# A change to a kernel

A Trainium2 kernel in raw Bass. Each change is traced through the code before it is run; then its result is given, and at the end why.

## The inputs

From the reference program:

~~~python
D_MODEL = 2048
BATCH = 1
SEQ = 256
DEPTH = 2
HEAD_DIM = 128
N_MIX_HEADS = D_MODEL // HEAD_DIM
A_HEADS = N_MIX_HEADS // 4
B_HEADS = (N_MIX_HEADS - A_HEADS) // 2
C_HEADS = N_MIX_HEADS - A_HEADS - B_HEADS
C_KV_HEADS = 2
A_KEY_DIM = 128
A_CHUNK = 16
DILATED_PATTERNS = ((128, 1), (512, 4), (2048, 16))
C_WINDOW = 128
BLOCK = 128
ROPE_THETA = 500000.0
ROPE_DIM = HEAD_DIM // 4
D_FF = 5632
CONV_WIDTH = 3
LN_EPS = 1e-5
ALPHA = (2 * DEPTH) ** 0.25
BETA = (8 * DEPTH) ** -0.25
A_KEY_WIDTH = A_HEADS * A_KEY_DIM
A_WIDTH = A_HEADS * HEAD_DIM
B_WIDTH = B_HEADS * HEAD_DIM
C_WIDTH = C_HEADS * HEAD_DIM
C_KV_WIDTH = C_KV_HEADS * HEAD_DIM
MIX_WIDTH = A_WIDTH + B_WIDTH + C_WIDTH
PROJ_SIZES = (A_KEY_WIDTH, A_KEY_WIDTH, A_WIDTH, A_WIDTH,
              B_WIDTH, B_WIDTH, B_WIDTH,
              C_WIDTH, C_KV_WIDTH, C_KV_WIDTH)
VALUE_BLOCKS = (2, 6, 9)
IN_WIDTH = sum(PROJ_SIZES)
kernel_name = "hybrid_hgrn2_dilated_swa_sink_convffn"
def setup_inputs(seed: int = 0) -> dict:
    key = jax.random.key(seed)
    ks = jax.random.split(key, 24)
    f32 = jnp.float32
    x = jax.random.normal(ks[0], (BATCH, SEQ, D_MODEL), f32)
    blocks = []
    for j, size in enumerate(PROJ_SIZES):
        w = jax.random.normal(ks[1 + j], (DEPTH, D_MODEL, size), f32) * D_MODEL ** -0.5
        if j in VALUE_BLOCKS:
            w = w * BETA
        blocks.append(w)
    w_in = jnp.concatenate(blocks, axis=-1)
    lb_logits = jax.random.normal(ks[11], (DEPTH, A_KEY_WIDTH), f32)
    a_norm_w = 1.0 + 0.02 * jax.random.normal(ks[12], (DEPTH, HEAD_DIM), f32)
    c_sinks = jax.random.normal(ks[13], (DEPTH, C_HEADS), f32)
    w_out = jax.random.normal(ks[14], (DEPTH, MIX_WIDTH, D_MODEL), f32) * (MIX_WIDTH ** -0.5) * BETA
    ln1_g = 1.0 + 0.02 * jax.random.normal(ks[15], (DEPTH, D_MODEL), f32)
    ln1_b = 0.02 * jax.random.normal(ks[16], (DEPTH, D_MODEL), f32)
    w_gate = jax.random.normal(ks[17], (DEPTH, D_MODEL, D_FF), f32) * D_MODEL ** -0.5
    w_up = jax.random.normal(ks[18], (DEPTH, D_MODEL, D_FF), f32) * (D_MODEL ** -0.5) * BETA
    conv_w = jax.random.normal(ks[19], (DEPTH, CONV_WIDTH, D_FF), f32) * CONV_WIDTH ** -0.5
    conv_b = 0.02 * jax.random.normal(ks[20], (DEPTH, D_FF), f32)
    w_down = jax.random.normal(ks[21], (DEPTH, D_FF, D_MODEL), f32) * (D_FF ** -0.5) * BETA
    ln2_g = 1.0 + 0.02 * jax.random.normal(ks[22], (DEPTH, D_MODEL), f32)
    ln2_b = 0.02 * jax.random.normal(ks[23], (DEPTH, D_MODEL), f32)
    return {"x": x, "w_in": w_in, "lb_logits": lb_logits, "a_norm_w": a_norm_w, "c_sinks": c_sinks,
            "w_out": w_out, "ln1_g": ln1_g, "ln1_b": ln1_b, "w_gate": w_gate, "w_up": w_up,
            "conv_w": conv_w, "conv_b": conv_b, "w_down": w_down, "ln2_g": ln2_g, "ln2_b": ln2_b}
def setup_inputs(seed=0):
    import zlib
    import numpy as np
    out = dict(_drawn_inputs(seed))
    spreads = {}
    factors = {'lb_logits': 5.882, 'a_norm_w': 23.48, 'c_sinks': 31.86, 'conv_b': 8.0}
    for name, (base, spread) in spreads.items():
        noise = np.random.default_rng([zlib.crc32(name.encode()), seed]).standard_normal(out[name].shape)
        drawn = base * np.exp(spread * noise) if base else spread * noise
        out[name] = __import__('jax').numpy.asarray(drawn.astype(out[name].dtype))
    for name, factor in factors.items():
        out[name] = (out[name] * factor).astype(out[name].dtype)
    return out
~~~

## The kernel

This version passes the check below. Parts that the changes do not touch are left out, as marked.

~~~python
import itertools
import math
from contextlib import ExitStack
import concourse.bass as bass
import numpy as np
from concourse import mybir
D_MODEL, SEQ, DEPTH, HEAD, D_FF, TAPS = 2048, 256, 2, 128, 5632, 3
A_HEADS, B_HEADS, C_HEADS, C_KV = 4, 6, 6, 2
PATTERNS, C_WINDOW = ((128, 1), (512, 4), (2048, 16)), 128
IN_WIDTH = (4 * A_HEADS + 3 * B_HEADS + C_HEADS + 2 * C_KV) * HEAD
ROPE_THETA, ROPE = 500000.0, HEAD // 4
EPS = 1e-5
ALPHA = (2 * DEPTH) ** 0.25
SCALE = HEAD ** -0.5
NEG = -1e30
P = 128
TT = SEQ // P
KT = D_MODEL // P
FT = D_FF // P
CW = 512
GK = 2
GC = KT // GK
GD = FT // GK
RING = 6
NC_IN, NC_OUT, NC_FF = IN_WIDTH // CW, D_MODEL // CW, D_FF // CW
BASE_OUT = NC_IN * GC
OUT_SETS_AT = (96, 99, 102)
OUT_SETS = len(OUT_SETS_AT)
OUT_STEP = (94, *OUT_SETS_AT[1:])
OUT_FORM_STEP = (62, 68, 74)
OUT_LENGTHS = (GC, GC - OUT_SETS, GC - OUT_SETS, GC)
OUT_STARTS = [BASE_OUT + sum(OUT_LENGTHS[:c]) for c in range(NC_OUT)]
# ... lines 33 to 39 stand in the diff
HALF_GROUPS = [2 * (GD - len(a)) for a in SETS_AT]
DOWN = sum(HALF_GROUPS)
DOWN_ENDS = [HALF_GROUPS[0] // 2, HALF_GROUPS[0], HALF_GROUPS[0] + HALF_GROUPS[1] // 2, DOWN]
PREPARED = len(SETS_AT[0])
FORM_STEP = [a - 1 for a in SET_AFTER]
SUM_STEP = SET_AFTER
LOW_STEP = [a + 1 - half for (half, i), a in zip(SETS, SET_AFTER)]
PRODUCTS = ("A12", "S4", "A11", "S3", "S1", "S2", "A22")
FACTORS = ("B21", "B22", "B11", "T3", "T1", "T2", "T4")
PER_SET = len(FACTORS)
SLOT = {"T1": 0, "B11": 1, "B12": 2, "T3": 2, "B21": 3, "B22": 4, "T2": 5, "T4": 6}
RUNS = ((3, 5), (0, 3), (5, 7))
RUN_OF = [next(r for r, (lo, hi) in enumerate(RUNS) if lo <= SLOT[name] < hi) for name in FACTORS]
LAST_READ = (4, 2)
TARGET = (0, 2, 4, 7, 5, 6, 1)
GROUPS = BASE_DOWN + DOWN
def down_group(n):
    c = next(c for c in range(NC_OUT) if n < DOWN_ENDS[c])
    first = (0, *DOWN_ENDS)[c]
    return c, n - first, n - first + len(SETS_AT[c // 2])
def ring_slot(layer, n):
    return (layer * GROUPS + n) % RING
def ring_fill(layer, n):
    return (layer * GROUPS + n) // RING + 1
LAG = 3
SKEW = 5
X_PIECES = (14, 16, 18, 20)
WARM = 2
# ... lines 68 to 103 left out
MIX_ORDER = [2, 3, 4, 5, 6, 7, 0, 1]
def out_group(p):
    c = next(c for c in range(NC_OUT) if p < OUT_ENDS[c])
    j = p - OUT_STARTS[c]
    return c, j, MIX_ORDER[j + GC - OUT_LENGTHS[c]]
# ... lines 109 to 121 left out
for n in range(GC):
    WHEN["mixsplit", n] = BASE_OUT - 4 + n + (n >= GC - 2)
# ... lines 124 to 148 left out
def bank_uses():
    uses = [[("xturn", 0)] for _ in range(8)]
    for p in range(BASE_FFN):
        if p < BASE_OUT and p % GC == 0:
# ... lines 153 to 160 left out
        for kind, k in STEPS.get(p, ()):
            banks = {"turn": None, "level": (6, 7) if k == 0 else (6 + k % 2,), "score": (6 + k % 2,),
                     "flip": (4,), "value": (5,), "hout": (6, 7), "mirror": (7,), "hturn": (4, 5)}.get(kind, ())
            if kind == "turn":
                banks = [4 + pair for pair in turned_pairs(ORDER[k])]
            for b in banks:
                uses[b].append((kind, k))
    uses[spare_bank(0)].append(("half", 0))
    for b in range(8):
        uses[b].append(("xturn", 1))
    for c in range(NC_OUT):
        for b in in_banks(c):
            uses[b].append(("down", c))
    for half in range(2):
        for b in (4, 5, 6, 7):
            uses[b].append(("prod", half))
    uses[spare_bank(1)].append(("half", 1))
    return uses
USES = bank_uses()
FULL = [[u for u in bank if u[0] not in ("proj", "out", "down", "half", "prod", "oprod")] for bank in USES]
PAR_LN = (2 * KT, 0)
PAR_CONV = 4 * KT
PAR_COLS = 4 * KT + (TAPS + 1) * FT
ACT_LINKS, FFN_LINKS = 8, 8 * NC_FF
LB_AT = GC + 1
PIECES = TT * NC_OUT
AFFINE_AT = GC + 1
# ... lines 188 to 194 stand in the diff
def program(nc, x, x_t, w_in, lb_t, a_norm_w, c_sinks, w_out, ln1_g, ln1_b, w_gate, w_up, par_t,
            w_down, ln2_g, ln2_b, c_ident, c_flip, c_bias, c_level, c_rope, out):
    F32, F32R, U8 = mybir.dt.float32, mybir.dt.float32r, mybir.dt.uint8
    ACT, ALU, AX = mybir.ActivationFunctionType, mybir.AluOpType, mybir.AxisListType
    ctx = ExitStack()
    with ctx:
        def sb(name, shape, dt=F32):
            return ctx.enter_context(nc.sbuf_tensor(name, shape, dt))
        def sem(name):
            return ctx.enter_context(nc.semaphore(name))
        raw_at = (nc.sbuf_base + 31) // 32 * 32
        raw = sb("raw", [P, RING, GK, CW])
        wlo = nc.alloc_sbuf_tensor_at("wlo", [P, RING, GK, CW], F32R, offset=raw_at)
        whi = sb("whi", [P, RING, GK, CW], F32R)
        xT_at = (nc.sbuf_base + 31) // 32 * 32
        xT = sb("xT", [P, KT, 2, SEQ], F32R)
        sraw = nc.alloc_sbuf_tensor_at("sraw", [P, 7, CW], F32, offset=xT_at)
        slo = nc.alloc_sbuf_tensor_at("slo", [P, 7, CW], F32R, offset=xT_at)
        shi = nc.alloc_sbuf_tensor_at("shi", [P, 7, CW], F32R, offset=xT_at + 7 * CW * 4)
        hsum = nc.alloc_sbuf_tensor_at("hsum", [P, GK, SEQ], F32, offset=xT_at + 14 * CW * 4)
        hform = nc.alloc_sbuf_tensor_at("hform", [P, 4, P], F32, offset=xT_at + 15 * CW * 4)
        xres = sb("xres", [P, TT, D_MODEL])
        mix_at = (nc.sbuf_base + 31) // 32 * 32
        mix = sb("mix", [P, KT, SEQ])
        forms = nc.alloc_sbuf_tensor_at("forms", [P, KT, 2, P], F32R, offset=mix_at)
        flat = mix[:, :, :].rearrange("p k s -> p (k s)")
        lnb2 = flat.rearrange("p (a d) -> p a d", a=2)
# ... lines 222 to 271 left out
        oraw = nc.alloc_sbuf_tensor_at("oraw", [P, 7, CW], F32, offset=out_at)
# ... lines 273 to 286 left out
        keys = (slice(0, P), slice(P, 3 * P))
        ps = ctx.enter_context(nc.psum_tensor("ps", [P, 8, CW], F32))
        raw_in = [sem(f"raw_in{s}") for s in range(RING)]
        hi_done, lo_done, pe_used = sem("hi_done"), sem("lo_done"), sem("pe_used")
        psum_full = [sem(f"psum_full{b}") for b in range(8)]
        psum_free = [sem(f"psum_free{b}") for b in range(8)]
        x_in, xres_in = [sem(f"x_in{b}") for b in range(GC)], sem("xres_in")
        const_in, rope_in, lb_in = sem("const_in"), sem("rope_in"), sem("lb_in")
        masks_in, params_in, small_in = sem("masks_in"), sem("params_in"), sem("small_in")
        ln1_in, ln2_in = sem("ln1_in"), sem("ln2_in")
        spare_set, warm_set = sem("spare_set"), sem("warm_set")
        half_in, half_hi, half_lo = sem("half_in"), sem("half_hi"), sem("half_lo")
        half_x_in, first_xhi, first_x = sem("half_x_in"), sem("first_xhi"), sem("first_x")
        lb_max, lb_exp = sem("lb_max"), sem("lb_exp")
        xhi_done, x_ready, natural = sem("xhi_done"), sem("x_ready"), sem("natural")
        scaled = sem("scaled")
        aff_half, half_xhi, half_x = sem("aff_half"), sem("half_xhi"), sem("half_x")
        rope_done, f_ready, qk_ready = sem("rope_done"), sem("f_ready"), sem("qk_ready")
        max_done, exp_done, prob_done = sem("max_done"), sem("exp_done"), sem("prob_done")
        ovar_done, ostd_done, gate_done, o_gated = (sem("ovar_done"), sem("ostd_done"), sem("gate_done"),
                                                    sem("o_gated"))
        ln_var, ln_std, ln_done = sem("ln_var"), sem("ln_std"), sem("ln_done")
        half_done, conv_done, silu_done = sem("half_done"), sem("conv_done"), sem("silu_done")
        h_full, h_hi, h_done = sem("h_full"), sem("h_hi"), sem("h_done")
        act_link, dve_link, pool_link, ffn_link = (sem("act_link"), sem("dve_link"), sem("pool_link"),
                                                   sem("ffn_link"))
        taps_done, centred = sem("taps_done"), [sem(f"centred{t}") for t in range(TT)]
# ... lines 314 to 324 stand in the diff
        fin_done, out_done, first_rows = sem("fin_done"), sem("out_done"), sem("first_rows")
        CREDIT = RING
        def wait_full(eng, layer, bank, use):
            eng.wait_ge(psum_full[bank], layer * len(FULL[bank]) + (FULL[bank].index(use) + 1))
        def wait_free(pe, layer, bank, use):
            pe.wait_ge(psum_free[bank], layer * len(USES[bank]) + (USES[bank].index(use) + 1))
        def wait_read(eng, layer, bank, use):
            eng.wait_ge(psum_free[bank], layer * len(USES[bank]) + (USES[bank].index(use) + 2))
        def wait_groups(eng, layer, n):
            eng.wait_ge(pe_used, layer * GROUPS + (n + CREDIT))
        def naturals(layer, which):
            return PIECES * (2 * layer + which)
        def carry_wait(eng, n):
            if eng is nc.vector:
                eng.memset(spare[:, n:n + 1], 0.0)
            else:
                eng.tensor_tensor(spare[:, n:n + 1], spare[:, 0:1], spare[:, 0:1], ALU.add)
        class Link:
            def __init__(self, eng, semaphore):
                self.eng, self.sem, self.base, self.n = eng, semaphore, 0, 0
            def __call__(self, ins):
                self.n += 1
                ins.then_inc(self.sem, 1)
                self.eng.wait_ge(self.sem, self.base + self.n)
        def set_count(layer, k):
            return layer * len(SETS) + k + 1
        def pair_count(layer, pair):
            return layer * PREPARED + pair + 1
        def third_form(pair):
            if pair < len(SETS_AT[1]):
# ... lines 355 to 367 left out
        def oset_count(layer, k):
            return layer * OUT_SETS + k + 1
        def out_operand(k, name):
# ... lines 371 to 373 left out
            return xT[:, GK * MIX_ORDER[k] + kk, :, t * P:(t + 1) * P]
# ... lines 375 to 378 left out
        def _(sp):
            def load(w, layer, moving, n, row, col):
                s = ring_slot(layer, moving + n)
                wait_groups(sp, layer, moving + n + 1 - RING)
                if row == 0:
                    sp.sem_inc(first_rows, 1)
                src = w[bass.ds(layer, 1), row * P:(row + GK) * P, bass.ds(col, CW)]
                sp.dma_start(raw[:, s, :, :], src.rearrange("l (k p) n -> p (l k) n", p=P)).then_inc(raw_in[s], 16)
            for layer in range(DEPTH):
                for i, chunk in enumerate(ORDER[:2]):
                    for j in range(GC):
                        if layer == 0 and i == 0 and j == 0:
                            sp.dma_start(raw[:, 0, 0, :], w_in[0, 0:P, chunk * CW:(chunk + 1) * CW])\
                                .then_inc(half_in, 16)
                            sp.dma_start(raw[:, 0, 1, :], w_in[0, P:2 * P, chunk * CW:(chunk + 1) * CW])\
                                .then_inc(raw_in[0], 16)
                            continue
                        if layer == 0 and i == 0 and AHEAD <= j < RING:
                            sp.wait_ge(raw_in[j - AHEAD], 16)
                        if layer == 0 and i == 0:
                            sp.dma_start(mix[:, GK * j:GK * (j + 1), :], x_t[j * GK * P:(j + 1) * GK * P, :].rearrange(
                                "(k p) s -> p k s", p=P)).then_inc(x_in[j], 16)
                        load(w_in, layer, 0, i * GC + j, j * GK, chunk * CW)
                for chunk in range(4, NC_IN - 2):
                    for j in range(GC):
                        load(w_in, layer, chunk * GC, j - 2 * GC, j * GK, chunk * CW)
                for i in range(NC_IN - 4, NC_IN):
                    for j in range(GC):
                        load(w_in, layer, 0, i * GC + j, j * GK, ORDER[i] * CW)
                for p in range(BASE_OUT, BASE_FFN):
                    c, _, pair = out_group(p)
# ... lines 410 to 423 stand in the diff
                            load(w, layer, c * (2 * GC), BASE_FFN + half * GC + j, j * GK, c * CW)
                for n in range(DOWN):
                    c, _, pair = down_group(n)
                    load(w_down, layer, 0, BASE_DOWN + n, pair * GK, c * CW)
                    if n - RING in SET_LOAD:
                        k = SET_LOAD.index(n - RING)
# ... lines 430 to 442 stand in the diff
                    if c == POOL_PIECE:
                        sp.wait_ge(pool_fin, t + 1)
                    else:
                        sp.wait_ge(fin_done, POOL_PIECE * t + c + 1)
                    sp.dma_start(rows[t, :, c * CW:(c + 1) * CW], xres[:, t, c * CW:(c + 1) * CW])\
                        .then_inc(out_done, 16)
            sp.wait_ge(out_done, 16 * TT * NC_OUT)
        @block.gpsimd
        def _(pool):
            link = Link(pool, pool_link)
            pool.memset(spare[:, 0:1], 0.0)
            pool.memset(eps[:, :], EPS)
            pool.memset(sinks[:, 0:B_HEADS], NEG).then_inc(spare_set, 1)
            pool.wait_ge(spare_set, 1)
            pool.wait_ge(x_ready, GC - 1)
            pool.dma_start(lbw[:, 0, :, :], lb_t[:, :, :]).then_inc(lb_in, 16)
            pool.dma_start(ident[:, :], c_ident[:, :]).then_inc(const_in, 16)
            def row(a, layer):
                return a[layer:layer + 1, :]
            def affine_op(layer, n):
                wait_groups(pool, layer, BASE_FFN + AFFINE_AT + 2 * n)
                if n == 0:
                    for b in range(8):
                        wait_full(pool, layer, b, ("xturn", 1))
                    pool.wait_ge(ln1_in, layer * 32 + 32)
                c, t, a = n // (2 * TT), n // 2 % TT, n % 2
                cols = slice(c * CW, (c + 1) * CW)
# ... lines 470 to 474 left out
            def constants(layer):
# ... lines 476 to 479 left out
                pool.dma_start(anorm[:, :], row(a_norm_w, layer).broadcast_to([P, HEAD])).then_inc(small_in, 16)
                pool.dma_start(sinks[:, B_HEADS:N_HEADS], row(c_sinks, layer).broadcast_to([P, C_HEADS]))\
                    .then_inc(small_in, 16)
            for layer in range(DEPTH):
# ... lines 484 to 559 left out
                pool.dma_start(lnb1[:, 0, :], row(ln1_g, layer).broadcast_to([P, D_MODEL])).then_inc(ln1_in, 16)
                pool.dma_start(lnb1[:, 1, :], row(ln1_b, layer).broadcast_to([P, D_MODEL])).then_inc(ln1_in, 16)
# ... lines 562 to 564 left out
                pool.wait_ge(set_used, PER_SET * set_count(layer, len(SETS) - 1))
                carry_wait(pool, 3)
                pool.dma_start(lnb2[:, 0, :], row(ln2_g, layer).broadcast_to([P, D_MODEL])).then_inc(ln2_in, 16)
                pool.dma_start(lnb2[:, 1, :], row(ln2_b, layer).broadcast_to([P, D_MODEL])).then_inc(ln2_in, 16)
# ... lines 569 to 575 left out
        def _(act):
# ... lines 577 to 618 left out
                            split_hi(layer, 0, BASE_FFN + n)
                        elif t == 1 - (n < LAG - 1) and layer + 1 < DEPTH:
                            split_hi(layer + 1, 0, n)
                    if layer * 2 + which == 2 * DEPTH - 1:
                        act.wait_ge(ln_scale, 2 * DEPTH + t)
                        cols = slice(POOL_PIECE * CW, (POOL_PIECE + 1) * CW)
                        act.activation(xres[:, t, cols], xres[:, t, cols], ACT.Identity, scale=lns[:, 2, t:t + 1],
                                       bias=lns[:, 0, t:t + 1]).then_inc(z_done, 1)
            def gain_or_bias(layer, n):
                a, c = divmod(n, POOL_PIECE)
                bank = (GAIN_BANKS, BIAS_BANKS)[a][c]
                if n == 0:
                    act.wait_ge(ln2_in, 32 * DEPTH)
                    act.wait_ge(h_full, layer * PAIRS + PAIRS)
                wait_read(act, layer, bank, ("down", 2) if bank < 4 else ("prod", 1))
                act.activation(ps[:, bank, :], lnb2[:, a, c * CW:(c + 1) * CW], ACT.Copy).then_inc(gb_ready, 1)
            def low_sum(layer, c, half, q):
                wait_groups(act, layer, c * (2 * GC) + (BASE_FFN + (half + 1) * GC))
                b = 4 * half + 2 * q
                act.activation(fsum[:, q, :, :], ps[:, b:b + 2, SEQ:2 * SEQ], ACT.Copy).then_inc(half_done, 1)
            def silu(layer, c, q):
                act.wait_ge(conv_done, layer * PAIRS + c * 2 + (q + 1))
                act.activation(fsilu[:, q, :, :], fconv[:, q, :, :], ACT.Silu).then_inc(silu_done, 1)
            def hidden_hi(layer, c, q):
                act.wait_ge(h_full, layer * PAIRS + c * 2 + (q + 1))
                act.activation(hT[:, bass.ds(c * 4 + 2 * q, 2), 0, :], fconv[:, q, :, :], ACT.Copy)\
                    .then_inc(h_hi, 1)
# ... lines 646 to 654 stand in the diff
                slots = slice(*RUNS[run])
                act.activation(shi[:, slots, :], sraw[:, slots, :], ACT.Copy).then_inc(set_hi, 1)
            def out_steps(layer, p):
                for k in range(OUT_SETS):
                    count = oset_count(layer, k)
                    if p == OUT_FORM_STEP[k] + 1:
# ... lines 661 to 669 stand in the diff
                        act.activation(ohi[:, 5:7, :], oraw[:, 5:7, :], ACT.Copy).then_inc(oset_hi, 1)
            def form_high(layer, pair):
                act.wait_ge(hform_done, 3 * pair_count(layer, pair))
                act.activation(three_forms(pair)[:, :, 0, :], hform[:, 0:3, :], ACT.Copy)
                act.activation(third_form(pair)[:, 0, :], hform[:, 3, :], ACT.Copy).then_inc(hform_hi, 1)
            def set_steps(layer, n):
                for k in range(len(SETS)):
                    if k < PREPARED and n == FORM_STEP[k] + 1:
                        form_high(layer, k)
                    if n == SUM_STEP[k]:
                        set_high(layer, k, 0)
                    if n == LOW_STEP[k]:
                        set_high(layer, k, 1)
                        set_high(layer, k, 2)
            def ffn_chunk(layer, c, first):
                for j in range(GC):
                    if first:
                        x_affine(layer, 1, j)
                    if not first or j >= LAG:
                        split_hi(layer, c * (2 * GC), BASE_FFN + j)
                    if not first:
                        if j in (3, 5):
                            low_sum(layer, c - 1, 1, (j - 3) // 2)
                        if j in (4, 6):
                            hidden_hi(layer, c - 1, (j - 4) // 2)
                for j in range(GC):
                    split_hi(layer, c * (2 * GC), BASE_FFN + GC + j)
                    if j in (3, 5):
# ... lines 698 to 700 left out
            for layer in range(DEPTH):
                link.base, link.n = layer * ACT_LINKS, 0
                for p in range(BASE_FFN + PRE):
# ... lines 704 to 716 left out
                    for step, k in STEPS.get(p - LAG, ()):
# ... lines 718 to 780 left out
                        if step == "mixsplit":
                            b = MIX_ORDER[k]
                            wait_groups(act, layer, BASE_OUT - GC + b + 1)
# ... lines 784 to 797 left out
                for n in range(DOWN):
# ... lines 799 to 804 left out
                    if layer == DEPTH - 1 and 0 <= n - GB_AT < 2 * POOL_PIECE // GB_STEP:
                        for k in range(GB_STEP):
                            gain_or_bias(layer, GB_STEP * (n - GB_AT) + k)
# ... lines 808 to 815 left out
        def _(dve):
# ... lines 817 to 881 left out
            def y_chunk(layer, which, c, banks):
# ... lines 883 to 890 left out
                if which == 0 and behind:
                    dve.wait_ge(oset_used, PER_SET * oset_count(layer, OUT_SETS - 1))
                if which == 1 and behind:
                    dve.wait_ge(set_used, PER_SET * set_count(layer, (PREPARED, len(SETS))[c // 2] - 1))
# ... lines 895 to 919 left out
                    link(dve.tensor_tensor(second, second, tokens(7), ALU.add))
                if part == 2:
                    link(dve.tensor_tensor(xres[:, 0, b], xres[:, 0, b], ps[:, 6, :], ALU.add))
                    link(dve.tensor_tensor(xres[:, :, b], xres[:, :, b], tokens(5), ALU.add))
            def free_products():
                for b in (4, 5, 6, 7):
                    dve.nop().then_inc(psum_free[b], 1)
            def chunk_stats(c):
                cols = slice(c * CW, (c + 1) * CW)
                for t in range(TT):
                    last = dve.bn_stats(stats[:, t, c, :], xres[:, t, cols])
                link(last)
            def out_form_sums(layer, k):
                count, b = oset_count(layer, k), MIX_ORDER[k]
                if count > 1:
                    dve.wait_ge(oform_lo, count - 1)
                wait_read(dve, layer, 5, ("value", 2 * b + 1 - A_HEADS))
                a11, a21, a12, a22 = (mix[:, 2 * b + kk, t * P:(t + 1) * P] for kk in range(GK) for t in range(TT))
                dve.tensor_tensor(kl[:, 0, :], a21, a22, ALU.add).then_inc(oform_done, 1)
                dve.tensor_tensor(kl[:, 3, :], a11, a21, ALU.subtract)
                dve.wait_ge(oform_done, 3 * count - 2)
                dve.tensor_tensor(kl[:, 1, :], kl[:, 0, :], a11, ALU.subtract).then_inc(oform_done, 1)
                dve.wait_ge(oform_done, 3 * count - 1)
                dve.tensor_tensor(kl[:, 2, :], a12, kl[:, 1, :], ALU.subtract).then_inc(oform_done, 1)
            def out_form_low(layer, k):
                dve.wait_ge(oform_hi, oset_count(layer, k))
                dve.tensor_tensor(oforms[k][:, :, 1, :], kl[:, :, :], oforms[k][:, :, 0, :].bitcast(F32),
# ... lines 947 to 954 stand in the diff
                dve.tensor_tensor(oraw[:, 0:3:2, :], oraw[:, 2:5:2, :], oraw[:, 1:3, :], ALU.subtract)\
                    .then_inc(oset_sums, 1)
                dve.wait_ge(oset_sums, 3 * count - 2)
                dve.tensor_tensor(slot("T2"), slot("B22"), slot("T1"), ALU.subtract).then_inc(oset_sums, 1)
                dve.wait_ge(oset_sums, 3 * count - 1)
                dve.tensor_tensor(slot("T4"), slot("B21"), slot("T2"), ALU.subtract).then_inc(oset_sums, 1)
                dve.wait_ge(oset_sums, 3 * count)
                for run in range(len(RUNS)):
                    slots = slice(*RUNS[run])
                    dve.wait_ge(oset_hi, len(RUNS) * (count - 1) + run + 1)
                    dve.tensor_tensor(olo[:, slots, :], oraw[:, slots, :], ohi[:, slots, :].bitcast(F32),
                                      ALU.subtract).then_inc(oset_lo, 1)
            def out_steps(layer, p):
                summed = OUT_SETS_AT[-1] + 3
                if p == summed:
                    y_chunk(layer, 0, 1, out_banks(1))
                if p == summed + 1:
                    add_products(layer, 0, 1, 0)
                if p == summed + 2:
                    add_products(layer, 0, 1, 1)
                    chunk_stats(1)
                if p == summed + 3:
                    add_products(layer, 0, 1, 2)
                    free_products()
                if p == summed + 4:
                    y_chunk(layer, 0, 2, out_banks(2))
                for k in range(OUT_SETS):
                    if p == OUT_FORM_STEP[k]:
                        out_form_sums(layer, k)
                    if p == OUT_FORM_STEP[k] + 2:
                        out_form_low(layer, k)
                    if p == OUT_STEP[k]:
                        out_set(layer, k)
            def form_sums(layer, pair):
                count = pair_count(layer, pair)
                k0 = GK * pair
                if count > 1:
                    dve.wait_ge(hform_lo, count - 1)
                dve.tensor_tensor(hsum[:, :, :], hT[:, k0:k0 + GK, 0, :].bitcast(F32),
                                  hT[:, k0:k0 + GK, 1, :].bitcast(F32), ALU.add).then_inc(hsum_done, 1)
                dve.wait_ge(hsum_done, count)
                a11, a21, a12, a22 = hsum[:, 0, 0:P], hsum[:, 0, P:SEQ], hsum[:, 1, 0:P], hsum[:, 1, P:SEQ]
                dve.tensor_tensor(hform[:, 0, :], a21, a22, ALU.add).then_inc(hform_done, 1)
                dve.tensor_tensor(hform[:, 3, :], a11, a21, ALU.subtract)
                dve.wait_ge(hform_done, 3 * count - 2)
                dve.tensor_tensor(hform[:, 1, :], hform[:, 0, :], a11, ALU.subtract).then_inc(hform_done, 1)
                dve.wait_ge(hform_done, 3 * count - 1)
                dve.tensor_tensor(hform[:, 2, :], a12, hform[:, 1, :], ALU.subtract).then_inc(hform_done, 1)
            def form_low(layer, pair):
                dve.wait_ge(hform_hi, pair_count(layer, pair))
                dve.tensor_tensor(three_forms(pair)[:, :, 1, :], hform[:, 0:3, :],
                                  three_forms(pair)[:, :, 0, :].bitcast(F32), ALU.subtract)
                dve.tensor_tensor(third_form(pair)[:, 1, :], hform[:, 3, :], third_form(pair)[:, 0, :].bitcast(F32),
                                  ALU.subtract).then_inc(hform_lo, 1)
            def set_sum(layer, k, part):
# ... lines 1010 to 1017 stand in the diff
                        .then_inc(set_sums, 1)
                else:
                    dve.wait_ge(set_sums, 3 * count - 2)
                    dve.tensor_tensor(slot("T2"), slot("B22"), slot("T1"), ALU.subtract).then_inc(set_sums, 1)
                    dve.wait_ge(set_sums, 3 * count - 1)
                    dve.tensor_tensor(slot("T4"), slot("B21"), slot("T2"), ALU.subtract).then_inc(set_sums, 1)
            def set_low(layer, k):
                count = set_count(layer, k)
                dve.wait_ge(set_sums, 3 * count)
                for run in range(len(RUNS)):
                    slots = slice(*RUNS[run])
                    dve.wait_ge(set_hi, len(RUNS) * (count - 1) + run + 1)
                    dve.tensor_tensor(slo[:, slots, :], sraw[:, slots, :], shi[:, slots, :].bitcast(F32),
                                      ALU.subtract).then_inc(set_lo, 1)
            def set_steps(layer, n):
                for half in range(2):
                    summed = SETS_AT[half][-1] + 3
                    if n == summed:
                        y_chunk(layer, 1, 2 * half, in_banks(2 * half))
                    if n == summed + 1:
# ... lines 1038 to 1044 stand in the diff
                        free_products()
                if n == DOWN_ENDS[1] + LAG:
                    y_chunk(layer, 1, 1, in_banks(1))
                for k in range(len(SETS)):
                    if n == SUM_STEP[k]:
                        set_sum(layer, k, 0)
                    if k < PREPARED and n == FORM_STEP[k]:
                        form_sums(layer, k)
                    if k < PREPARED and n == FORM_STEP[k] + 1:
                        form_low(layer, k)
                    if n == LOW_STEP[k]:
                        set_sum(layer, k, 1)
                        set_low(layer, k)
            def last_chunk_and_norm(layer, which):
                c, banks = NC_OUT - 1, (out_banks, in_banks)[which](NC_OUT - 1)
                last_norm = layer * 2 + which == 2 * DEPTH - 1
                cols, late = slice(c * CW, (c + 1) * CW), banks[0] if last_norm else spare_bank(which)
                early_cols, late_cols = slice(c * CW, c * CW + HW), slice(c * CW + HW, (c + 1) * CW)
                for t in range(TT):
                    records = NC_OUT
                    if t == 0:
                        dve.wait_ge(first_tile, layer * 2 + (which + 1))
                    else:
                        dve.wait_ge(half_tile, layer * 2 + (which + 1))
                    if which == 0:
                        dve.scalar_tensor_tensor(xres[:, t, cols], xres[:, t, cols], ALPHA, ps[:, banks[t], :],
                                                 ALU.mult, ALU.add).then_inc(psum_free[banks[t]], 1)
                    else:
# ... lines 1073 to 1179 left out
            for layer in range(DEPTH):
                for p in range(BASE_FFN + PRE):
# ... lines 1182 to 1207 left out
                    for step, k in STEPS.get(p - LAG, ()):
# ... lines 1209 to 1286 left out
                        if step == "mixsplit":
                            b = MIX_ORDER[k]
# ... lines 1289 to 1296 left out
                for n in range(DOWN):
# ... lines 1298 to 1308 left out
        def _(pe):
# ... lines 1310 to 1463 left out
            def out_set_of_products(layer, k):
                pe.wait_ge(oform_lo, oset_count(layer, k))
                for i, (name, factor) in enumerate(zip(PRODUCTS, FACTORS)):
# ... lines 1467 to 1471 left out
                    pe.wait_ge(oset_lo, len(RUNS) * (oset_count(layer, k) - 1) + RUN_OF[i] + 1)
# ... lines 1473 to 1476 left out
                    pe.matmul(ps[:, bank, :], lo, ohi[:, slot, :], start=False, stop=last and bank != 2)\
                        .then_inc(oset_used, 1)
            def set_of_products(layer, k):
# ... lines 1480 to 1484 left out
                for i, (name, factor) in enumerate(zip(PRODUCTS, FACTORS)):
                    bank, first, last = TARGET[i], pair == 0, pair == len(SETS_AT[half]) - 1
# ... lines 1487 to 1490 left out
                    pe.wait_ge(set_lo, len(RUNS) * (set_count(layer, k) - 1) + RUN_OF[i] + 1)
# ... lines 1492 to 1496 left out
                    pe.matmul(ps[:, bank, :], lo, shi[:, s, :], start=False, stop=last and bank != 2)\
                        .then_inc(set_used, 1)
            for layer in range(DEPTH):
# ... lines 1500 to 1503 left out
                for p in range(BASE_FFN - SKEW):
                    i, j = p // GC, p % GC
                    if p < BASE_OUT:
# ... lines 1507 to 1527 left out
                    else:
                        if p < BASE_OUT:
# ... lines 1530 to 1649 left out
                skewed_end(layer, 0, BASE_FFN - SKEW, xT, MIX_ORDER[-SKEW:], out_banks(NC_OUT - 1))
# ... lines 1651 to 1656 left out
                for n in range(DOWN - SKEW):
# ... lines 1658 to 1674 left out
    count = sum(((lag >= 0) & (lag % d == 0) & (lag // d <= w // d)).astype(np.float64) for w, d in PATTERNS)
# ... lines 1676 to 1693 left out
_INS = ["x", "x_t", "w_in", "lb_t", "a_norm_w", "c_sinks", "w_out", "ln1_g", "ln1_b", "w_gate", "w_up", "par_t",
        "w_down", "ln2_g", "ln2_b"]
# ... lines 1696 to 1720 left out
~~~

## The check

Each version is built for the chip and then run in the instruction-level simulator with its race detector on. The run must end, and the outputs must be finite and agree with the reference within bounds. A version can fail by a data race, a semaphore race, a deadlock, NaN or inf, wrong values, a read of memory that it has not written, or a refusal by the build. The simulator fills memory that was never written with NaN and refuses most reads of bytes that still belong to an earlier tile.

## Change 1, to the kernel above

~~~diff
--- before.py
+++ after.py
@@ -33,7 +33,7 @@
 OUT_ENDS = [OUT_STARTS[c] + OUT_LENGTHS[c] for c in range(NC_OUT)]
 BASE_FFN = OUT_ENDS[-1]
 BASE_DOWN = BASE_FFN + 2 * NC_FF * GC
-SETS_AT = ((8, 12, 16, 20, 24, 28), (40, 43, 46, 49, 52, 54))
+SETS_AT = ((8, 12, 16, 20, 24, 28), (40, 43, 46, 49, 52))
 SETS = [(half, i) for half in range(2) for i in range(len(SETS_AT[half]))]
 SET_AFTER = [SETS_AT[half][i] for half, i in SETS]
 SET_LOAD = [-1] + SET_AFTER[:-1]
@@ -188,7 +188,7 @@
 TAIL_CHUNK = NC_FF - (2 * D_MODEL * 4) // (4 * 2 * SEQ * 4)
 PAIRS = 2 * NC_FF
 POOL_PIECE = NC_OUT - 1
-GB_AT, GB_STEP = 61, 2
+GB_AT, GB_STEP = 60, 1
 GAIN_BANKS, BIAS_BANKS = (4, 5, 6), (7, 0, 1)
 ROWS_AT = 128
 MASKS = 16 * 3
@@ -314,11 +314,11 @@
         half_tile = sem("half_tile")
         first_tile, ln_scale, ln_act = sem("first_tile"), sem("ln_scale"), sem("ln_act")
         pool_fin, z_done, gb_ready = sem("pool_fin"), sem("z_done"), sem("gb_ready")
-        set_in = [sem(f"set_in{kk}") for kk in range(GK)]
+        set_in = sem("set_in")
         set_sums, set_hi, set_lo, set_used = sem("set_sums"), sem("set_hi"), sem("set_lo"), sem("set_used")
         hsum_done, hform_done, hform_hi, hform_lo = (sem("hsum_done"), sem("hform_done"), sem("hform_hi"),
                                                      sem("hform_lo"))
-        oset_in = [sem(f"oset_in{kk}") for kk in range(GK)]
+        oset_in = sem("oset_in")
         oset_sums, oset_hi, oset_lo, oset_used = (sem("oset_sums"), sem("oset_hi"), sem("oset_lo"),
                                                   sem("oset_used"))
         oform_done, oform_hi, oform_lo = sem("oform_done"), sem("oform_hi"), sem("oform_lo")
@@ -410,14 +410,14 @@
                     load(w_out, layer, 0, p, pair * GK, c * CW)
                     if p - RING in (BASE_OUT, *OUT_SETS_AT[:-1]):
                         k = (BASE_OUT, *OUT_SETS_AT[:-1]).index(p - RING)
-                        for kk in (1, 0):
-                            if k == 0:
-                                wait_groups(sp, layer, BASE_OUT + 1)
-                            else:
-                                sp.wait_ge(oset_used, PER_SET * (oset_count(layer, k) - 2) + LAST_READ[kk])
-                            row = (GK * MIX_ORDER[k] + kk) * P
-                            sp.dma_start(oraw[:, 2 * kk + 1:2 * kk + 3, :].rearrange("p s n -> p (s n)"),
-                                         w_out[layer, row:row + P, CW:3 * CW]).then_inc(oset_in[kk], 16)
+                        if k == 0:
+                            wait_groups(sp, layer, BASE_OUT + 1)
+                        else:
+                            sp.wait_ge(oset_used, PER_SET * (oset_count(layer, k) - 2) + max(LAST_READ))
+                        row = GK * MIX_ORDER[k] * P
+                        sp.dma_start(oraw[:, 1:5, :].rearrange("p (k s) n -> p k (s n)", k=GK),
+                                     w_out[layer, row:row + GK * P, CW:3 * CW]
+                                     .rearrange("(k p) n -> p k n", p=P)).then_inc(oset_in, 16)
                 for c in range(0, NC_FF):
                     for half, w in enumerate((w_gate, w_up)):
                         for j in range(GC):
@@ -430,13 +430,12 @@
                         half, pair = SETS[k]
                         if k == 0:
                             wait_groups(sp, layer, BASE_DOWN)
-                        for kk in (1, 0):
-                            if layer + k > 0:
-                                sp.wait_ge(set_used, PER_SET * (set_count(layer, k) - 2) + LAST_READ[kk])
-                            row = (GK * pair + kk) * P
-                            sp.dma_start(sraw[:, 2 * kk + 1:2 * kk + 3, :].rearrange("p s n -> p (s n)"),
-                                         w_down[layer, row:row + P, half * 2 * CW:(half + 1) * 2 * CW])\
-                                .then_inc(set_in[kk], 16)
+                        if layer + k > 0:
+                            sp.wait_ge(set_used, PER_SET * (set_count(layer, k) - 2) + max(LAST_READ))
+                        row = GK * pair * P
+                        sp.dma_start(sraw[:, 1:5, :].rearrange("p (k s) n -> p k (s n)", k=GK),
+                                     w_down[layer, row:row + GK * P, half * 2 * CW:(half + 1) * 2 * CW]
+                                     .rearrange("(k p) n -> p k n", p=P)).then_inc(set_in, 16)
             rows = out.rearrange("b (t p) d -> (b t) p d", p=P)
             for t in range(TT):
                 for c in range(NC_OUT - t):
@@ -646,9 +645,8 @@
             def set_high(layer, k, run):
                 count = set_count(layer, k)
                 if run == 0:
-                    act.wait_ge(set_in[1], 16 * count)
+                    act.wait_ge(set_in, 16 * count)
                 elif run == 1:
-                    act.wait_ge(set_in[0], 16 * count)
                     act.wait_ge(set_sums, 3 * count - 2)
                 else:
                     act.wait_ge(set_sums, 3 * count)
@@ -661,9 +659,8 @@
                         act.wait_ge(oform_done, 3 * count)
                         act.activation(oforms[k][:, :, 0, :], kl[:, :, :], ACT.Copy).then_inc(oform_hi, 1)
                     if p == OUT_STEP[k]:
-                        act.wait_ge(oset_in[1], 16 * count)
+                        act.wait_ge(oset_in, 16 * count)
                         act.activation(ohi[:, 3:5, :], oraw[:, 3:5, :], ACT.Copy).then_inc(oset_hi, 1)
-                        act.wait_ge(oset_in[0], 16 * count)
                         act.wait_ge(oset_sums, 3 * count - 2)
                         act.activation(ohi[:, 0:3, :], oraw[:, 0:3, :], ACT.Copy).then_inc(oset_hi, 1)
                         act.wait_ge(oset_sums, 3 * count)
@@ -947,8 +944,7 @@
                                   ALU.subtract).then_inc(oform_lo, 1)
             def out_set(layer, k):
                 count = oset_count(layer, k)
-                for kk in range(GK):
-                    dve.wait_ge(oset_in[kk], 16 * count)
+                dve.wait_ge(oset_in, 16 * count)
                 if count > 1:
                     dve.wait_ge(oset_used, PER_SET * (count - 1))
                 slot = lambda name: oraw[:, SLOT[name], :]
@@ -1010,8 +1006,7 @@
                 count = set_count(layer, k)
                 slot = lambda name: sraw[:, SLOT[name], :]
                 if part == 0:
-                    for kk in range(GK):
-                        dve.wait_ge(set_in[kk], 16 * count)
+                    dve.wait_ge(set_in, 16 * count)
                     if count > 1:
                         dve.wait_ge(set_used, PER_SET * (count - 1))
                     dve.tensor_tensor(sraw[:, 0:3:2, :], sraw[:, 2:5:2, :], sraw[:, 1:3, :], ALU.subtract)\
@@ -1038,7 +1033,6 @@
                         add_products(layer, 1, 2 * half, 0)
                     if n == summed + 2:
                         add_products(layer, 1, 2 * half, 1)
-                    if n == (summed + 2, DOWN - 1)[half]:
                         chunk_stats(2 * half)
                     if n == summed + 3:
                         add_products(layer, 1, 2 * half, 2)
~~~

### Trace

1. Hunks in order.
   - `SETS_AT[1]` loses its sixth entry and 54; it becomes 40, 43, 46, 49, 52.
   - `GB_AT, GB_STEP` go from 61, 2 to 60, 1 (ACT fills of banks 4,5,6,7,0,1).
   - `set_in` and `oset_in` become one semaphore each.
   - SP: the two 128-row loads of `oraw` become one of 256 rows, waiting on `max(LAST_READ)`.
   - SP: the same for `sraw`.
   - ACT `set_high`: run 0 waits on `set_in`; the run 1 wait on `set_in[0]` goes.
   - ACT `out_steps`: the same with `oset_in`.
   - DVE `out_set` and `set_sum`: one wait replaces two.
   - DVE `set_steps`: `chunk_stats(2)` moves from n = `DOWN - 1` to `summed + 2`.

2. Derived counts. D_FF/128 = 44 and GD = 22. `HALF_GROUPS` = [2·(22−6), 2·(22−5)] = [32, 34] and DOWN = 66. `DOWN_ENDS` = [16, 32, 49, 66]. `down_group(32)` gives c=2, pair 5; n=48 gives pair 21; n=49 gives c=3, pair 5; n=65 gives pair 21. The half-1 sets cover pairs 0 to 4. Every pair appears once per chunk.

3. Does the ring survive? BASE_OUT is 88, BASE_FFN is 88+26=114, and BASE_DOWN is 114+176=290. GROUPS goes from 354 to 356. The old value is a multiple of 6; the new one leaves 2. Layer 1 group 0 therefore lands in slot 2 with fill 356//6+1 = 60. In layer 0, slot 2 last holds n=350, fill 59. `ring_slot` and `ring_fill` both use the running index, and `wait_groups` uses `layer * GROUPS`. The only printed fixed slot, `raw[:, 0, 0, :]`, stands under `layer == 0`. The shift is consistent in all printed code.

4. Set counts. `len(SETS)` is 11, so `set_count(0,10)`=11 and `set_count(1,0)`=12. Each set gives 7 to `set_used`, 3 to `set_sums`, 3 to `set_hi` and 3 to `set_lo`. The first load of layer 1 waits for 7·10+4 = 74, inside layer 0's last set (70 to 77). `y_chunk` for the second half waits on index `len(SETS)-1`=10, giving 77. The pool's wait before loading `lnb2` is also 77 in layer 0. These agree.

5. `SET_LOAD` is now [-1,8,12,16,20,24,28,40,43,46,49]. Loads go out at n = 5,14,18,22,26,30,34,46,49,52,55, eleven of them, all below 66. The last follows `load` of group 55, which needs groups through 49 used, and then asks for four products of set 9 (at 49). That set does not need group 55 or the new set. No cycle appears; the old kk=0 half made the same demand of 4.

6. Shapes of the merged load. `oraw[:, 1:5, :]` is [128,4,512]; with k=2 it becomes [128,2,1024]. The source is 256 rows by 1024 columns and becomes [128,2,1024]. k=0 fills slots 1,2 with rows 0..127 (B11, B12), and k=1 fills slots 3,4 (B21, B22). The old `2*kk+1` gave those same slots. The partition remains dim 0 and the later step is inside the row. The innermost run is contiguous. It goes out on SP as a plain copy, without a cast by the declared types. The down columns `half*1024` match too.

7. Could the load overwrite live bytes? `FACTORS` order is B21, B22, B11, T3, T1, T2, T4. Slots 3,4 are finished after two products; slots 1,2 after four. `max(LAST_READ)`=4 covers all. `slo` lies on `sraw`, so PE's low reads fall under the same count. The DVE reads of B21 for T4 precede its own `set_lo`: `set_low` waits `set_sums` for 3·count. ACT's reads of runs 0 and 1 precede `set_hi`, which DVE awaits before `set_lo`, and product 4 waits for `set_lo` of run 1. The chain closes.

8. For k = 0 of the out sets the wait is `wait_groups(sp, layer, BASE_OUT + 1)`, as for both old halves. In layer 0 of the down sets it is `wait_groups(sp, layer, BASE_DOWN)`. Neither is weakened.

9. Can one semaphore be met by the wrong DMA? The Trainium skill's DMA page warns that two DMAs in flight on one semaphore can fill each other's count. Here load k+1 is issued only after four products of set k, which need `set_lo`, which needs both DVE's and ACT's waits for load k. So only one load is ever in flight, and value 16·count has one meaning. The out sets follow the same chain through `oset_used`; at a layer's first out set, the prior layer's sets were all used before `y_chunk` (`oset_used` wait), long before.

10. ACT lost its second arrival wait. In `set_high` run 1, slots 0 to 2 include slot 1, written by DMA. Run 0 on the same engine already waited for the whole load, and `set_sums` comes after DVE's wait. Overwriting `shi[:, 0:3]` is guarded by `set_sums` ≥ 3·count−2, whose increment follows DVE's `set_used` ≥ 7·(count−1). Run 0 overwrites `shi` slots 3,4 after at least four products. Both hold; `ohi` likewise.

11. `chunk_stats(2)` at n = 57. `summed` is 52+3 = 55: `y_chunk` at 55, parts 0, 1, 2 at 56, 57, 58. Does part 2 still change chunk 2? Part 2 writes `xres[:, 0, b]` and `xres[:, :, b]`. The definition of `b` is left out, but the half-0 call has the same chunk parity and already takes its statistics after part 1. Part 1 ends with a linked add. The number of links is unchanged, as is the count of statistics.

12. Gains and biases. `0 <= n - 60 < 6` gives n = 60..65, one piece each, all six, within DOWN = 66. Pieces 0..3 use banks 4,5,6,7 and wait for `("prod", 1)` to be freed, done at DVE n=58. Pieces 4,5 use banks 0,1 and wait for `("down", 2)`, freed by `y_chunk` at 55 if `in_banks(2)` is 0,1; its body is left out and unchanged. ACT's wait at 60 needs DVE step 58, which needs products at 52. The high splits for those were issued by ACT earlier. `ln2_in` needs `set_used` 154 in layer 1, reached by set 10 at 52. No cycle.

13. `third_form` tests `pair < len(SETS_AT[1])`. With 6 entries all prepared pairs took the true branch; now pair 5 takes the other one. That branch and `three_forms` are left out. Pair 5 is now also read plainly from `hT[:, 10:12]` in groups 32 and 49, so its form must not lie over `hT`. The test on exactly this length suggests a distinction between pairs still needed and pairs spent, but its storage cannot be seen. No printed line shows a clash. `PREPARED` stays 6, and half-1 sets use pairs 0 to 4, all prepared.

14. Chunk 2 now ends at 49, with sets after it at 49 and 52. `stop=last and bank != 2` uses `len(SETS_AT[half]) - 1`=4, so the last set still closes banks 0 and 1 after the chunk's last plain group at 48. Bank 2 is left for chunk 3, which runs to 65. The start flags are in lines left out.

15. Weighing. No printed fault was found. The riskiest new access is the merged load into `sraw[:, 1:5, :]`, closed by the wait for `PER_SET * (set_count(layer, k) - 2) + max(LAST_READ)`. The residual doubt is the unseen branch for pair 5. The forecast is that the version passes.

Verdict before the run: it passes the check (chance of passing: 83 in 100).

### Result

The version passed the check. It also gave the right result on a Trainium2 chip.

## Why change 1 passed

A near version deadlocked:

~~~text
DeadlockException: Deadlock detected!
simulate(): machine quiescent with 12 timeline(s) still parked — deadlock:
  Core 0: DVE is stuck at I-9418 (EventSemaphore, just before kernel.py:1115): gb_ready (Sem191) is 4 and must be >= 6. Everything found on this core that adds to it has run; ACT I-5428 (Activation, kernel.py:634) is the last in program order.
  Core 0: PE is stuck at I-22417 (EventSemaphore, just after kernel.py:1387): barrier_Pool_Activation_PE_DVE_SP_release (Sem97) is 0 and must be >= 1. PL I-22424 (EventSemaphore) would add 4, but comes 7 instructions after I-2197, where PL is stuck.
[cut]
~~~

From that version to this one (the hunks that bear on the fault; 8 others are left out):

~~~diff
--- before.py
+++ after.py
@@ -34,5 +34,5 @@
 BASE_FFN = OUT_ENDS[-1]
 BASE_DOWN = BASE_FFN + 2 * NC_FF * GC
-SETS_AT = ((8, 12, 16, 20, 24, 28), (40, 43, 46, 49, 52, 55))
+SETS_AT = ((8, 12, 16, 20, 24, 28), (40, 43, 46, 49, 52))
 SETS = [(half, i) for half in range(2) for i in range(len(SETS_AT[half]))]
 SET_AFTER = [SETS_AT[half][i] for half, i in SETS]
@@ -189,5 +189,5 @@
 PAIRS = 2 * NC_FF
 POOL_PIECE = NC_OUT - 1
-GB_AT, GB_STEP = 62, 2
+GB_AT, GB_STEP = 60, 1
 GAIN_BANKS, BIAS_BANKS = (4, 5, 6), (7, 0, 1)
 ROWS_AT = 128
~~~

The place where it could most easily have broken is the window in which ACT issues the six gain and bias pieces: `if layer == DEPTH - 1 and 0 <= n - GB_AT < 2 * POOL_PIECE // GB_STEP:` under `for n in range(DOWN):`. `gb_ready` rises only there, and DVE needs 6.

In the near version the second half has six sets, so `DOWN` is 32 + 32 = 64 and n ends at 63. `GB_AT, GB_STEP = 62, 2` asks for n = 62, 63, 64. The last step never comes, so pieces 4 and 5 are never issued. The message says this exactly: `gb_ready` "is 4 and must be >= 6", and "Everything found on this core that adds to it has run". PE stuck at the closing barrier follows from it.

In this version five sets give `DOWN` = 32 + 34 = 66, and `GB_AT, GB_STEP = 60, 1` uses n = 60 to 65, six pieces. The kernel before the change used 61, 62, 63 with `DOWN` = 64, also three whole steps. The deciding rule comes from the code: `GB_AT + 2 * POOL_PIECE // GB_STEP` must not exceed `DOWN` (66 here, 65 against 64 in the near version). The message confirms it. The eight other hunks between the two versions are not printed; the message leaves nothing in the deadlock for them to explain.

The trace in hindsight. The forecast was right. Step 12 decided it: it counts n = 60..65, one piece each, "all six, within DOWN = 66", the very bound that the near version misses. Step 15 ranks the merged `sraw` load as riskiest instead; that load is soundly closed in steps 7 and 9.



Steps 11 (`b`), 12 (`in_banks`), 13 (`third_form`, `three_forms`) and 14 (start flags, the purpose of bank 2) rest partly on left-out lines. The pass settles those doubts for the checked run, pair 5's form included; the chip run gave right results too.

To carry over. When a change alters the trip count of a loop that also issues work in a window of fixed steps, count the window's last step against the new bound and the total increments against what the waiting engine needs.
